# A change to a kernel

A Trainium2 kernel in Tile for eight cores. Each change is traced through the code before it is run; then its result is given, and at the end why.

## The inputs

From the reference program:

~~~python
D_MODEL = 1024
BATCH = 1
SEQ = 2048
DEPTH = 2
N_MIXERS = 2
N_LAYERS_A = (DEPTH + 1) // 2
N_LAYERS_B = DEPTH // 2
MIX_WIDTH = D_MODEL
CONV_WIDTH = 3
CONV_GROUPS = 8
POOL_WINDOWS = (2, 4, 8, 16)
N_POOL_GROUPS = len(POOL_WINDOWS)
POOL_GROUP_DIM = MIX_WIDTH // N_POOL_GROUPS
PLE_DIM = 256
EPS = 1e-6
kernel_name = "hybrid_shortconv_pool_ple_trunk"
_drawn_inputs = setup_float32
def setup_float32(seed: int = 0) -> dict:
    key = jax.random.key(0)
    ks = jax.random.split(key, 16)
    f32 = jnp.float32
    E, D, G = MIX_WIDTH, D_MODEL, POOL_GROUP_DIM
    nrm = lambda k, shape, fan_in: jax.random.normal(k, shape, f32) * (fan_in ** -0.5)
    gain = lambda k, shape: 1.0 + 0.02 * jax.random.normal(k, shape, f32)
    return {
        "x": jax.random.normal(ks[0], (BATCH, SEQ, D), f32),
        "p": jax.random.normal(ks[1], (DEPTH, BATCH, SEQ, PLE_DIM), f32),
        "norm_mix": gain(ks[2], (DEPTH, D)),
        "a_w_in": nrm(ks[3], (N_LAYERS_A, D, 4 * E), D),
        "a_w_conv": nrm(ks[4], (N_LAYERS_A, CONV_WIDTH, E), CONV_WIDTH),
        "a_w_out": nrm(ks[5], (N_LAYERS_A, E, D), E),
        "b_w_in": nrm(ks[6], (N_LAYERS_B, D, 2 * E), D),
        "b_w_grp": nrm(ks[7], (N_LAYERS_B, N_POOL_GROUPS, G, G), G),
        "b_scale": gain(ks[8], (N_LAYERS_B, E)),
        "b_w_out": nrm(ks[9], (N_LAYERS_B, E, D), E),
        "ple_norm": gain(ks[10], (DEPTH, D)),
        "ple_w_gate": nrm(ks[11], (DEPTH, D, D), D),
        "ple_w_proj": nrm(ks[12], (DEPTH, PLE_DIM, D), PLE_DIM),
        "final_norm": gain(ks[13], (D,)),
    }
def setup_float32(seed=0):
    import zlib
    import numpy as np
    out = dict(_drawn_inputs(seed))
    spreads = {}
    factors = {'b_scale': 25.352, 'ple_norm': 29.417, 'final_norm': 7.523}
    for name, (base, spread) in spreads.items():
        noise = np.random.default_rng([zlib.crc32(name.encode()), seed]).standard_normal(out[name].shape)
        drawn = base * np.exp(spread * noise) if base else spread * noise
        out[name] = __import__('jax').numpy.asarray(drawn.astype(out[name].dtype))
    for name, factor in factors.items():
        out[name] = (out[name] * factor).astype(out[name].dtype)
    return out
def setup_inputs():
    return {k: jnp.asarray(v).astype(jnp.bfloat16) for k, v in setup_float32(0).items()}
~~~

## The kernel

This version passes the check below.

~~~python
from contextlib import ExitStack
import numpy as np
import concourse.bass as bass
import concourse.tile as tile
from concourse import mybir
from concourse.libnrt import PhysicalAddress, get_dma_mask_from_physical, logical_to_physical_core_id
from concourse.masks import make_identity
F32 = mybir.dt.float32
BF = mybir.dt.bfloat16
ACT = mybir.ActivationFunctionType
ALU = mybir.AluOpType
P = 128
K = 8
D = 1024
T = 256
EPS = 1e-6
WINDOWS = (2, 4, 8, 16)
RG = [list(range(8))]
def input_shard_spec():
    s = ("core_a", "core_b", "hbm")
    return {
        "x": (None, s, None),
        "p": (None, None, s, None),
    }
def _core_table():
    t = np.zeros((8, 1 + 4 * 16), dtype=np.float32)
    for pid in range(8):
        t[pid, 0] = 0.0 if pid == 0 else 1.0
        for g, w in enumerate(WINDOWS):
            for i in range(16):
                t[pid, 1 + g * 16 + i] = 1.0 / min(pid * T + i + 1, w)
    return t
GROUPS = (range(1, 3), range(3, 6), range(6, 8))
QB = (80, 48)
def span(ranks):
    return slice(ranks.start, ranks[-1] + 1, ranks.step)
def gather_rank0(tc, cc, groups, sems, dst, src):
    relay_sem = sems[0]
    def phys(arm, r):
        return logical_to_physical_core_id(arm.logical - arm.logical % 8 + r, arm.node_id_4)
    for arm in tc.SwitchCoreId([mybir.EngineType.Pool]):
        r = arm.logical % 8
        def mask(a, b):
            return get_dma_mask_from_physical(phys(arm, a), phys(arm, b))
        def count(a, b):
            return bin(mask(a, b)).count("1")
        def put(slot, data, sem, to):
            pa = PhysicalAddress.from_phys(phys(arm, to), node_id=arm.node_id_4)
            cc.remote_dma(dst[:, slot, :], data, remote_sem=sem, pid=pa.pnc, routing_id=pa.rid, dma_engine_mask=mask(r, to))
        def sem_of(slot):
            return [sem for sem, ranks in zip(sems, groups) if slot in ranks][0]
        def via(k):
            return 4 if k == 6 else k
        if r == 0:
            cc.wait_entry_barrier(synchronizes=[dst])
            for sem, ranks in zip(sems, groups):
                cc.wait_inc(sem, sum(count(via(k), 0) for k in ranks), acquire=[dst[:, span(ranks), :]])
        elif via(r) != r:
            put(r, src, relay_sem, via(r))
        else:
            if r == 4:
                cc.wait_entry_barrier(synchronizes=[dst[:, 6, :]])
            put(r, src, sem_of(r), 0)
            if r == 4:
                cc.wait_inc(relay_sem, count(6, 4), acquire=[dst[:, 6, :]])
                put(6, dst[:, 6, :], sem_of(6), 0)
def kernel(tc, ins, outs):
    nc = tc.nc
    out = outs[0].rearrange("b s d -> (b s) d") if len(outs[0].shape) == 3 else outs[0]
    table = nc.inline_tensor(_core_table(), name="core_table")
    pid_s = nc.sync.partition_id()
    pid_v = nc.vector.partition_id()
    prev_v = nc.vector.snap((pid_v + 7) % 8)
    prev_g = nc.gpsimd.snap((nc.gpsimd.partition_id() + 7) % 8)
    with ExitStack() as st:
        _kernel(tc, nc, ins, out, table, pid_s, prev_v, prev_g, st)
def _kernel(tc, nc, ins, out, table, pid_s, prev_v, prev_g, st):
    x, p = ins["x"], ins["p"]
    const = st.enter_context(tc.sbuf_pool(name="const", bufs=1))
    wp = st.enter_context(tc.sbuf_pool(name="wp", bufs=6))
    ap = st.enter_context(tc.sbuf_pool(name="acts", bufs=1))
    tp = st.enter_context(tc.sbuf_pool(name="tmp", bufs=2))
    pp = st.enter_context(tc.psum_pool(name="ps", bufs=6))
    sp = st.enter_context(tc.psum_pool(name="stat", bufs=2))
    st.enter_context(tc.manual_schedule(engines={mybir.EngineType.PE, mybir.EngineType.DVE, mybir.EngineType.Activation, mybir.EngineType.Pool}))
    V, S, G, PE = nc.vector, nc.scalar, nc.gpsimd, nc.tensor
    def a4(name):
        return ap.tile([P, K, T], BF, name=name, tag="a4", bufs=8)
    def k2(name):
        return ap.tile([P, D], BF, name=name, tag="k2", bufs=8)
    def b16(name):
        return tp.tile([P, 2, T], BF, name=name, tag="b16", bufs=6)
    def f32(name):
        return tp.tile([P, 2, T], F32, name=name, tag="f32", bufs=2)
    def psum():
        return pp.tile([P, 512], F32, name="acc")
    def pair(ps):
        return ps[:].rearrange("p (j t) -> p j t", j=2)
    xt = []
    for i in range(2):
        t = k2(f"x{i}")
        t = t[:].rearrange("p (a n) -> p a n", a=2)
        nc.sync.dma_start(out=t, in_=x[0, :, i * 512 : (i + 1) * 512].rearrange("(a q) n -> q a n", a=2))
        xt.append(t)
    vrowa = const.tile([16, P], BF, name="vrowa")
    S.dma_start(out=vrowa[:], in_=ins["norm_mix"].rearrange("l (k p) -> (l k) p", p=P))
    ones = const.tile([P, 512], BF, name="ones")
    V.memset(ones[:], 1.0)
    half = const.tile([P, 2], F32, name="half")
    V.memset(half[:], -0.5)
    inv = const.tile([P, 1], BF, name="inv")
    V.memset(inv[:], 1.0 / D)
    warm = const.tile([P, 2], BF, name="warm")
    S.activation(out=warm[:], in_=half[:], func=ACT.Sigmoid)
    ident = const.tile([P, P], BF, name="ident")
    make_identity(nc, ident[:])
    vrow = const.tile([56, P], BF, name="vrow")
    G.dma_start(out=vrow[0:16, :], in_=ins["ple_norm"].rearrange("l (k p) -> (l k) p", p=P))
    G.dma_start(out=vrow[16:40, :], in_=ins["a_w_conv"].rearrange("a c (k p) -> (a c k) p", p=P))
    G.dma_start(out=vrow[40:48, :], in_=ins["b_scale"].rearrange("a (k p) -> (a k) p", p=P))
    G.dma_start(out=vrow[48:56, :], in_=ins["final_norm"].rearrange("(k p) -> k p", p=P))
    ctab = const.tile([P, 65], F32, name="ctab")
    G.dma_start(out=ctab[:], in_=table[bass.ds(G.partition_id(), 1), :].broadcast_to([P, 65]))
    def wunit(src, c0, name, step=4):
        t = wp.tile([P, K, D], BF, name="w", tag="w")
        v = src.rearrange("(k q) n -> q k n", q=P)
        for h in range(2):
            for kk in range(0, K, step):
                nc.sync.dma_start(
                    out=t[:, kk : kk + step, h * 512 : h * 512 + 512],
                    in_=v[:, kk : kk + step, c0 + h * 512 : c0 + h * 512 + 512],
                )
        return t
    def wproj(l):
        t = wp.tile([P, 2, D], BF, name="wsmall", bufs=3)
        nc.sync.dma_start(out=t[:], in_=ins["ple_w_proj"][l].rearrange("(k q) n -> q k n", q=P))
        return t
    w_in = ins["a_w_in"][0]
    wc = wunit(w_in, D, "c", step=2)
    wv = wunit(w_in, 2 * D, "v")
    ptok = []
    for l in range(2):
        t = ap.tile([P, 2, 256], BF, name=f"ptok{l}")
        nc.sync.dma_start(out=t[:], in_=p[l, 0].rearrange("(a q) e -> q a e", q=P))
        ptok.append(t)
    wb = wunit(w_in, 0, "b")
    wz = wunit(w_in, 3 * D, "z")
    wpj0 = wproj(0)
    wo = wunit(ins["a_w_out"][0], 0, "oa")
    wg0 = wunit(ins["ple_w_gate"][0], 0, "g0")
    wu = wunit(ins["b_w_in"][0], 0, "u")
    wpj1 = wproj(1)
    wz2 = wunit(ins["b_w_in"][0], D, "z2")
    wgrp = wp.tile([P, 4, 2, 256], BF, name="wsmall", bufs=3)
    nc.sync.dma_start(out=wgrp[:], in_=ins["b_w_grp"][0].rearrange("g (k q) n -> q g k n", q=P))
    wob = wunit(ins["b_w_out"][0], 0, "ob")
    wg1 = wunit(ins["ple_w_gate"][1], 0, "g1")
    fg = const.tile([P, D], BF, name="fg")
    nc.sync.dma_start(out=fg[:], in_=ins["final_norm"].rearrange("(o d) -> o d", o=1).broadcast_to([P, D]))
    def dummies(n):
        ps = sp.tile([P, 512], F32, name="stat")
        for _ in range(n):
            PE.matmul(ps[:], lhsT=ones[:, 0:P], rhs=ones[:], start=True, stop=True)
    def kouter(w, act, prs, hook=None):
        tl = [psum() for _ in prs]
        for k in range(K):
            for i, pr in enumerate(prs):
                for j in range(2):
                    m = 2 * pr + j
                    PE.matmul(tl[i][:, j * T : (j + 1) * T], lhsT=w[:, k, m * P : (m + 1) * P], rhs=act[:, k, :], start=(k == 0 and j == 0), stop=(k == K - 1), skip_group_check=True)
            if hook and k in hook:
                hook[k]()
        return tl
    def mouter(w, act, pr, hook=None):
        ps = psum()
        for j in range(2):
            if j and hook:
                hook()
            m = 2 * pr + j
            for k in range(K):
                PE.matmul(ps[:, j * T : (j + 1) * T], lhsT=w[:, k, m * P : (m + 1) * P], rhs=act[:, k, :], start=(k == 0 and j == 0), stop=(k == K - 1), skip_group_check=True)
        return ps
    def phase(w, act, epi):
        for pr in range(4):
            epi(pr, mouter(w, act, pr))
    def rpow(ms, n, name, q=P):
        me = tp.tile([P, 2], F32, name=name + "m")
        V.tensor_scalar(out=me[0:q, 0:n], in0=ms, scalar1=EPS, scalar2=None, op0=ALU.add)
        r = tp.tile([P, 2], F32, name=name)
        G.tensor_tensor(out=r[0:q, 0:n], in0=me[0:q, 0:n], in1=half[0:q, 0:n], op=ALU.pow)
        return r
    def diag(r):
        dg = []
        for a in range(2):
            t = tp.tile([P, P], BF, name="dg")
            V.tensor_scalar(out=t[:], in0=ident[:], scalar1=r[:, a : a + 1], scalar2=None, op0=ALU.mult)
            dg.append(t)
        return dg
    def rbcast(dg, stat, name):
        for a in range(2):
            PE.matmul(stat[:, a * P : (a + 1) * P], lhsT=ones[:, 0:P], rhs=dg[a][:], start=(a == 0), stop=True, skip_group_check=True)
        R = ap.tile([P, T], BF, name=name)
        S.copy(out=R[:], in_=stat[:, 0:T])
        return R
    def stats(sq, stat, halves=(0, 1)):
        for i, k in enumerate(range(K)):
            for a in halves:
                PE.matmul(stat[:, 256 + a : 257 + a], lhsT=sq[:, k, a * P : (a + 1) * P], rhs=inv[:], start=(k == 0 and a == halves[0]), stop=(k == K - 1), skip_group_check=True)
    def scale_w(E, w, g, k, h=None):
        sl = slice(0, D) if h is None else slice(h * 512, h * 512 + 512)
        if E is S:
            S.activation(out=w[:, k, sl], in_=w[:, k, sl], func=ACT.Copy, scale=col(g, k))
        else:
            E.tensor_scalar(out=w[:, k, sl], in0=w[:, k, sl], scalar1=col(g, k), scalar2=None, op0=ALU.mult)
    def bc(R):
        return R[:].unsqueeze(1).broadcast_to([P, 2, T])
    dummies(4)
    vps = pp.tile([P, 16], BF, name="acc")
    vecm = const.tile([P, 16], F32, name="vecm")
    xtp = [pp.tile([P, 4, T], BF, name="acc") for _ in range(2)]
    ssx = const.tile([P, 4], F32, name="ssx")
    PE.transpose(vps[:], vrowa[:], ident[0:16, 0:16])
    V.tensor_copy(vecm[:], vps[:])
    for i in range(2):
        for k in range(4):
            for a in range(2):
                PE.transpose(xtp[i][:, k, a * P : (a + 1) * P], xt[i][:, a, k * P : (k + 1) * P], ident[:])
        for a in range(2):
            sq = tp.tile([P, 512], BF, name="sqx", tag="f32", bufs=2)
            S.activation(out=sq[:], in_=xt[i][:, a, :], func=ACT.Square, scale=1.0 / 32, accum_out=ssx[:, 2 * i + a : 2 * i + a + 1])
    h = ap.tile([P, K, T], BF, name="h")
    xg = a4("xg")
    for k, n in ((0, 1), (1, 1), (2, 2), (4, 2), (6, 2)):
        V.tensor_tensor(
            out=xg[:, k : k + n, :], in0=xtp[k // 4][:, k % 4 : k % 4 + n, :],
            in1=vecm[:, k : k + n].unsqueeze(2).broadcast_to([P, n, T]), op=ALU.mult,
        )
    msx = const.tile([P, 2], F32, name="msx")
    G.tensor_tensor(out=msx[:], in0=ssx[:, 0:2], in1=ssx[:, 2:4], op=ALU.add)
    G.tensor_scalar(out=msx[:], in0=msx[:], scalar1=EPS, scalar2=None, op0=ALU.add)
    rx = tp.tile([P, 2], F32, name="rx")
    G.tensor_tensor(out=rx[:], in0=msx[:], in1=half[:], op=ALU.pow)
    dgx = diag(rx)
    for i in range(2):
        S.copy(out=h[:, i * 4 : i * 4 + 4, :], in_=xtp[i][:])
    vec = const.tile([P, 56], F32, name="vec")
    def col(i, k):
        if i < 2:
            return vecm[:, i * 8 + k : i * 8 + k + 1]
        return vec[:, (i - 2) * 8 + k : (i - 2) * 8 + k + 1]
    GM0, GM1, GP0, GP1, CW, SC = 0, 1, 2, 3, 4, 7
    statx = sp.tile([P, 512], F32, name="stat")
    ev = {}
    def cr():
        ev["R"] = rbcast(dgx, statx, "Rx")
    c_sb = a4("c_sb")
    xn = a4("xn")
    R2 = ap.tile([P, T], F32, name="R2")
    g1 = kouter(wc, xg, (0, 1), {6: cr})
    Rx = ev["R"]
    V.tensor_tensor(out=R2[:], in0=Rx[:], in1=Rx[:], op=ALU.mult)
    def epi_c(pr, ps):
        V.tensor_tensor(out=c_sb[:, 2 * pr : 2 * pr + 2, :], in0=pair(ps), in1=bc(R2), op=ALU.mult)
    epi_c(0, g1[0])
    epi_c(1, g1[1])
    for pr in range(4):
        V.tensor_tensor(out=xn[:, 2 * pr : 2 * pr + 2, :], in0=xg[:, 2 * pr : 2 * pr + 2, :], in1=bc(Rx), op=ALU.mult)
    g2 = kouter(wc, xg, (2, 3))
    epi_c(2, g2[0])
    epi_c(3, g2[1])
    vps = pp.tile([P, 56], BF, name="acc")
    PE.transpose(vps[:], vrow[:], ident[0:56, 0:56])
    S.copy(out=vec[:], in_=vps[:])
    dgain = k2("dgain")[:].rearrange("p (k c) -> p k c", k=K)
    for k in range(K):
        S.activation(out=dgain[:, k, :], in_=ident[:], func=ACT.Copy, scale=vec[:, 48 + k : 49 + k])
    idm = const.tile([P, P], BF, name="idm")
    V.tensor_scalar(out=idm[:], in0=ident[:], scalar1=1.0 / D, scalar2=None, op0=ALU.mult)
    r1q = const.tile([P, 1], F32, name="r1q")
    meq = const.tile([P, 2], F32, name="meq")
    V.memset(meq[:], 1.0)
    cv = ap.tile([P, K, T + 2], BF, name="cv", tag="halo")
    cvx = ap.tile([P, K, 2], BF, name="cvx")
    cve = ap.tile([P, 8, K, 2], BF, name="cve")
    def epi_v(pr, ps):
        V.tensor_tensor(out=cv[:, 2 * pr : 2 * pr + 2, 2:], in0=pair(ps), in1=c_sb[:, 2 * pr : 2 * pr + 2, :], op=ALU.mult)
    yc = a4("yc")
    def conv(pr):
        for m in (2 * pr, 2 * pr + 1):
            t0 = tp.tile([P, T], F32, name="cw0", tag="cw", bufs=4)
            S.activation(out=t0[:, 2:], in_=cv[:, m, 4:], func=ACT.Copy, scale=col(CW + 2, m))
            t1 = tp.tile([P, T], F32, name="cw1", tag="cw", bufs=4)
            V.scalar_tensor_tensor(out=t1[:, 2:], in0=cv[:, m, 3 : T + 1], scalar=col(CW + 1, m), in1=t0[:, 2:], op0=ALU.mult, op1=ALU.add)
            V.scalar_tensor_tensor(out=yc[:, m, 2:], in0=cv[:, m, 2:T], scalar=col(CW, m), in1=t1[:, 2:], op0=ALU.mult, op1=ALU.add)
    epi_v(0, mouter(wv, xg, 0))
    epi_v(1, mouter(wv, xg, 1))
    conv(0)
    epi_v(2, mouter(wv, xg, 2))
    conv(1)
    epi_v(3, mouter(wv, xg, 3))
    V.tensor_copy(cvx[:], cv[:, :, T : T + 2])
    with tc.collective(replica_groups=RG, shared_outs=[cve[:]], sems=1) as cc:
        inc = cc.remote_dma_broadcast_einops(
            cve[:].rearrange("p r k t -> p r (k t)"), cvx[:].rearrange("p k t -> p (k t)"), remote_sem=cc.sems[0], repeat="R p f -> S p R f"
        )
        cc.wait_inc(cc.sems[0], inc, acquire=[cve[:]])
    G.tensor_scalar(
        out=cv[:, :, 0:2], in0=cve[:, bass.ds(prev_g, 1), :, :].rearrange("p r k t -> p (r k) t"),
        scalar1=ctab[:, 0:1], scalar2=None, op0=ALU.mult,
    )
    acc2 = None
    for i in range(3):
        t = ap.tile([P, K, 2], F32, name=f"cfix{i}")
        G.tensor_tensor(
            out=t[:], in0=cv[:, :, i : i + 2], in1=vec[:, (CW - 2 + i) * 8 : (CW - 1 + i) * 8].unsqueeze(2).broadcast_to([P, K, 2]), op=ALU.mult
        )
        if acc2 is not None:
            G.tensor_tensor(out=t[:], in0=t[:], in1=acc2[:], op=ALU.add)
        acc2 = t
    G.tensor_copy(yc[:, :, 0:2], acc2[:])
    H = 16
    ue = ap.tile([P, 8, K, H], BF, name="ue")
    ex = ExitStack()
    cu = ex.enter_context(tc.collective(replica_groups=RG, shared_outs=[ue[:]], sems=1))
    pT = []
    for l in range(2):
        t = ap.tile([P, 2, T], BF, name=f"pT{l}")
        ps = pp.tile([P, 2, T], BF, name="acc")
        for e in range(2):
            for a in range(2):
                PE.transpose(ps[:, e, a * P : (a + 1) * P], ptok[l][:, a, e * P : (e + 1) * P], ident[:])
        S.copy(out=t[:], in_=ps[:])
        pT.append(t)
    bsb = a4("bsb")
    def epi_b(pr, ps):
        S.copy(out=bsb[:, 2 * pr : 2 * pr + 2, :], in_=pair(ps))
    epi_b(0, mouter(wb, xn, 0))
    conv(2)
    epi_b(1, mouter(wb, xn, 1))
    conv(3)
    epi_b(2, mouter(wb, xn, 2))
    epi_b(3, mouter(wb, xn, 3))
    y = yc
    for pr in range(4):
        sl = slice(2 * pr, 2 * pr + 2)
        V.tensor_tensor(out=y[:, sl, :], in0=yc[:, sl, :], in1=bsb[:, sl, :], op=ALU.mult)
    ma = y
    def epi_z(pr, ps):
        sl = slice(2 * pr, 2 * pr + 2)
        sg = b16("sg")
        S.activation(out=sg[:], in_=pair(ps), func=ACT.Sigmoid)
        zy = b16("zy")
        V.tensor_tensor(out=zy[:], in0=pair(ps), in1=y[:, sl, :], op=ALU.mult)
        V.tensor_tensor(out=ma[:, sl, :], in0=sg[:], in1=zy[:], op=ALU.mult)
    phase(wz, xn, epi_z)
    pj0 = a4("pj0")
    for pr in range(4):
        ps = psum()
        for j in range(2):
            m = 2 * pr + j
            for e in range(2):
                PE.matmul(ps[:, j * T : (j + 1) * T], lhsT=wpj0[:, e, m * P : (m + 1) * P], rhs=pT[0][:, e, :], start=(e == 0 and j == 0), stop=(e == 1), skip_group_check=True)
        S.copy(out=pj0[:, 2 * pr : 2 * pr + 2, :], in_=pair(ps))
    for k in range(4):
        scale_w(S, wg0, GP0, k)
    pid_a = S.partition_id()
    for k in (4, 5):
        scale_w(V, wg0, GP0, k)
    for k in (6, 7):
        scale_w(G, wg0, GP0, k)
    sq0 = a4("sq0")
    def epi_oa(pr, ps):
        sl = slice(2 * pr, 2 * pr + 2)
        V.tensor_tensor(out=h[:, sl, :], in0=pair(ps), in1=h[:, sl, :], op=ALU.add)
        S.activation(out=sq0[:, sl, :], in_=h[:, sl, :], func=ACT.Square)
    g1 = kouter(wo, ma, (0, 1))
    epi_oa(0, g1[0])
    epi_oa(1, g1[1])
    for pr in (2, 3):
        epi_oa(pr, mouter(wo, ma, pr))
    hbw = ap.tile([P, K * T + P - QB[1]], BF, name="hb", tag="a4", bufs=8)
    V.memset(hbw[:, K * T :], 0.0)
    hb = hbw[:, 0 : K * T].rearrange("p (k t) -> p k t", k=K)
    sq1 = a4("sq1")
    for k in (0, 1, 2):
        scale_w(V, wu, GM1, k)
    for k in (3, 4):
        scale_w(S, wu, GM1, k)
    def norm_first(w, act, sq, name, k_stat):
        stat = sp.tile([P, 512], F32, name="stat")
        g1 = kouter(w, act, (0, 1), {k_stat: lambda: stats(sq, stat)})
        dg = diag(rpow(stat[:, 256:258], 2, "r"))
        ev = {}
        def f():
            ev["R"] = rbcast(dg, stat, name)
        if k_stat < 5:
            f()
            g2 = [mouter(w, act, 2), mouter(w, act, 3)]
        else:
            g2 = [mouter(w, act, 2, f), mouter(w, act, 3)]
        return g1 + g2, ev["R"]
    gt, R0 = norm_first(wg0, h, sq0, "R0", 3)
    for k in (5, 6, 7):
        scale_w(G, wu, GM1, k)
    gts, gss = {}, {}
    def gate_t(pr):
        gts[pr] = f32("gt")
        V.tensor_tensor(out=gts[pr][:], in0=pair(gt[pr]), in1=bc(R0), op=ALU.mult)
        gss[pr] = b16("gs")
        S.activation(out=gss[pr][:], in_=gts[pr][:], func=ACT.Sigmoid)
    gate_t(0)
    for pr in range(4):
        if pr < 3:
            gate_t(pr + 1)
        sl = slice(2 * pr, 2 * pr + 2)
        q = b16("gq")
        V.tensor_tensor(out=q[:], in0=gss[pr][:], in1=pj0[:, sl, :], op=ALU.mult)
        V.tensor_tensor(out=hb[:, sl, :], in0=q[:], in1=h[:, sl, :], op=ALU.add)
        S.activation(out=sq1[:, sl, :], in_=hb[:, sl, :], func=ACT.Square)
    u = ap.tile([P, K, H + T], BF, name="u", tag="halo")
    ux = ap.tile([P, K, H], BF, name="ux")
    for k in (0, 1):
        scale_w(S, wz2, GM1, k)
    for k in (4, 5, 6, 7):
        scale_w(V, wz2, GM1, k)
    ut, R1 = norm_first(wu, hb, sq1, "R1", 6)
    for k in (2, 3):
        scale_w(S, wz2, GM1, k)
    def epi_u(pr):
        V.tensor_tensor(out=u[:, 2 * pr : 2 * pr + 2, H:], in0=pair(ut[pr]), in1=bc(R1), op=ALU.mult)
    d = a4("d")
    hn1 = a4("hn1")
    def win_sum(E, g):
        w = WINDOWS[g]
        cur = u[:, 2 * g : 2 * g + 2, H:]
        sh, n = 1, T
        while sh < w:
            nxt = tp.tile([P, 2, T], F32, name=f"win{sh}", tag="win" if E is V else "winp", bufs=2 if E is V else 3)
            E.tensor_tensor(out=nxt[:, :, 0 : n - sh], in0=cur[:, :, sh:n], in1=cur[:, :, 0 : n - sh], op=ALU.add)
            cur = nxt
            n -= sh
            sh *= 2
        return cur
    def win_mean(g, cur):
        w = WINDOWS[g]
        sl = slice(2 * g, 2 * g + 2)
        V.scalar_tensor_tensor(out=d[:, sl, H:], in0=cur[:, :, H - w + 1 : T - w + 1], scalar=1.0 / w, in1=u[:, sl, 2 * H :], op0=ALU.mult, op1=ALU.subtract)
    epi_u(0)
    epi_u(1)
    for pr in range(4):
        sl = slice(2 * pr, 2 * pr + 2)
        V.tensor_tensor(out=hn1[:, sl, :], in0=hb[:, sl, :], in1=bc(R1), op=ALU.mult)
    cur1 = win_sum(G, 1)
    epi_u(2)
    epi_u(3)
    V.tensor_copy(ux[:], u[:, :, T:])
    inc = cu.remote_dma_broadcast_einops(
        ue[:].rearrange("p r k t -> p r (k t)"), ux[:].rearrange("p k t -> p (k t)"), remote_sem=cu.sems[0], repeat="R p f -> S p R f"
    )
    cu.wait_inc(cu.sems[0], inc, acquire=[ue[:]])
    ex.close()
    cur2 = win_sum(G, 2)
    pj1 = k2("pj1")
    for n in range(2):
        ps = psum()
        for e in range(2):
            PE.matmul(ps[:], lhsT=pT[1][:, e, 0:P], rhs=wpj1[:, e, n * 512 : (n + 1) * 512], start=(e == 0), stop=(e == 1))
        S.copy(out=pj1[:, n * 512 : (n + 1) * 512], in_=ps[:])
    pjb_t = k2("pjb")
    pjb = pjb_t[:].rearrange("p (m t) -> p m t", m=K)
    for i in range(2):
        ps = psum()
        for j in range(4):
            m = 4 * i + j
            for e in range(2):
                PE.matmul(ps[:, j * P : (j + 1) * P], lhsT=wpj1[:, e, m * P : (m + 1) * P], rhs=pT[1][:, e, P:], start=(e == 0 and j == 0), stop=(e == 1), skip_group_check=True)
        S.copy(out=pjb[:, 4 * i : 4 * i + 4, :], in_=ps[:].rearrange("p (j t) -> p j t", j=4))
    szb = a4("szb")
    def epi_z2(pr, ps, later=False):
        sg = b16("sg2")
        S.activation(out=sg[:], in_=pair(ps), func=ACT.Sigmoid)
        zs = b16("zs")
        for j in range(2):
            S.activation(out=zs[:, j, :], in_=ps[:, j * T : (j + 1) * T], func=ACT.Copy, scale=col(SC, 2 * pr + j))
        def f():
            V.tensor_tensor(out=szb[:, 2 * pr : 2 * pr + 2, :], in0=sg[:], in1=zs[:], op=ALU.mult)
        if later:
            return f
        f()
    win_mean(0, win_sum(V, 0))
    win_mean(3, win_sum(V, 3))
    epi_z2(0, mouter(wz2, hn1, 0))
    V.tensor_scalar(
        out=u[:, :, 0:H], in0=ue[:, bass.ds(prev_v, 1), :, :].rearrange("p r k t -> p (r k) t"),
        scalar1=ctab[:, 0:1], scalar2=None, op0=ALU.mult,
    )
    cur, n = u, 2 * H
    em = ap.tile([P, K, H], F32, name="em")
    for g, w in enumerate(WINDOWS):
        sh = w // 2
        e = ap.tile([P, K, 2 * H], F32, name=f"edge{g}", tag="edge", bufs=2)
        V.tensor_tensor(out=e[:, 2 * g :, 0 : n - sh], in0=cur[:, 2 * g :, sh:n], in1=cur[:, 2 * g :, 0 : n - sh], op=ALU.add)
        cur = e
        n -= sh
        V.tensor_tensor(
            out=em[:, 2 * g : 2 * g + 2, :], in0=e[:, 2 * g : 2 * g + 2, n - H : n],
            in1=ctab[:, 1 + 16 * g : 17 + 16 * g].unsqueeze(1).broadcast_to([P, 2, H]), op=ALU.mult,
        )
    V.tensor_tensor(out=d[:, :, 0:H], in0=em[:], in1=u[:, :, H : 2 * H], op=ALU.subtract)
    win_mean(1, cur1)
    epi_z2(1, mouter(wz2, hn1, 1))
    win_mean(2, cur2)
    epi_z2(2, mouter(wz2, hn1, 2))
    last_z = epi_z2(3, mouter(wz2, hn1, 3), True)
    for k in (0, 1, 2):
        scale_w(S, wg1, GP1, k)
    for k in (5, 6, 7):
        scale_w(G, wg1, GP1, k)
    mb = a4("mb")
    for g in range(4):
        ps = psum()
        for j in range(2):
            for k in range(2):
                PE.matmul(ps[:, j * T : (j + 1) * T], lhsT=wgrp[:, g, k, j * P : (j + 1) * P], rhs=d[:, 2 * g + k, :], start=(k == 0 and j == 0), stop=(k == 1), skip_group_check=True)
        if g == 2:
            last_z()
        V.tensor_tensor(out=mb[:, 2 * g : 2 * g + 2, :], in0=pair(ps), in1=szb[:, 2 * g : 2 * g + 2, :], op=ALU.mult)
    for k in (3, 4):
        scale_w(V, wg1, GP1, k)
    sq2 = a4("sq2")
    oea = wp.tile([P, 8, D], BF, name="oea", tag="w")
    oeb = [wp.tile([P, 8, D], BF, name=f"oeb{b}", tag="w") for b in range(2)]
    ova = out.rearrange("(r a q) n -> a q r n", a=2, q=P)[0]
    ovt = out.rearrange("(r t) n -> t r n", t=T)
    ta = slice(0, P)
    def store(groups, dst, got, own, q, pid):
        q.dma_start(out=dst[:, 0, :], in_=own, cond=pid == 0)
        for ranks in groups:
            nc.sync.dma_start(out=dst[:, span(ranks), :], in_=got[:, span(ranks), :], cond=pid_s == 0)
    def ob_mm(ps, j, m, k, ts, first):
        n = ts.stop - ts.start
        PE.matmul(ps[:, j * n : (j + 1) * n], lhsT=wob[:, k, m * P : (m + 1) * P], rhs=mb[:, k, ts], start=first, stop=(k == K - 1), skip_group_check=True)
    def ob_epi(m, nm, ps, ts, sq=False):
        n = ts.stop - ts.start
        sl = slice(m, m + nm)
        V.tensor_tensor(out=hb[:, sl, ts], in0=ps[:, 0 : nm * n].rearrange("p (j t) -> p j t", j=nm), in1=hb[:, sl, ts], op=ALU.add)
        if sq:
            S.activation(out=sq2[:, sl, ts], in_=hb[:, sl, ts], func=ACT.Square)
    def ob_group(m, nm, ts, hook=None):
        ps = psum()
        for j in range(nm):
            for k in range(K):
                ob_mm(ps, j, m + j, k, ts, k == 0 and j == 0)
            if j == 0 and hook:
                hook()
        return ps
    LO, HI, ALL = range(4), range(4, 8), range(8)
    qw = sq2[:, :, P:]
    V.memset(qw[:, :, QB[1] :], 0.0)
    class Part:
        def __init__(self, b):
            self.b = b
            self.n = n = QB[b]
            self.tb = slice(b * QB[0], b * QB[0] + n)
            self.ts = slice(P + self.tb.start, P + self.tb.stop)
            self.rows = slice(0, n)
            self.op, self.o, self.sg = None, None, {}
            self.nb = 2 if b else 4
        def win(self, k):
            return hbw[:, k * T + self.ts.start : k * T + self.ts.start + P]
        def mm(self, ms, ks):
            n = self.n
            if ks[0] == 0 and ms[0] == 0:
                self.gp = [psum() for _ in range(8 // self.nb)]
            for m in ms:
                j = m % self.nb
                for k in ks:
                    PE.matmul(self.gp[m // self.nb][:, j * n : (j + 1) * n], lhsT=wg1[:, k, m * P : (m + 1) * P], rhs=hb[:, k, self.ts], start=(k == 0 and j == 0), stop=(k == K - 1), skip_group_check=True)
        def gram(self, ks):
            if ks[0] == 0:
                self.stat = sp.tile([P, 512], F32, name="stat")
            for k in ks:
                PE.matmul(self.stat[:, 256 : 256 + self.n], lhsT=self.win(k), rhs=hb[:, k, self.ts], start=(k == 0), stop=(k == K - 1), skip_group_check=True)
        def mean(self, c):
            w = self.rows
            junk = tp.tile([P, self.n], BF, name="junkq", bufs=1)
            V.scalar_tensor_tensor(out=junk[w, :], in0=self.stat[w, 256 : 256 + self.n], scalar=EPS * D, in1=idm[w, w], op0=ALU.add, op1=ALU.mult, accum_out=meq[w, c : c + 1])
        def rpow(self, r):
            self.mean(0)
            G.tensor_tensor(out=r[self.rows, 0:1], in0=meq[self.rows, 0:1], in1=half[self.rows, 0:1], op=ALU.pow)
        def rdiag(self, r):
            w = self.rows
            self.dg = tp.tile([P, self.n], BF, name="dgq")
            V.tensor_scalar(out=self.dg[w, :], in0=ident[w, w], scalar1=r[w, 0:1], scalar2=None, op0=ALU.mult)
        def rmm(self):
            PE.matmul(self.stat[:, 0 : self.n], lhsT=ones[self.rows, 0:P], rhs=self.dg[self.rows, :], start=True, stop=True, skip_group_check=True)
        def rcopy(self):
            self.Rb = tp.tile([P, self.n], BF, name="Rq")
            V.tensor_copy(self.Rb[:], self.stat[:, 0 : self.n])
        def scale_t(self, m, nm):
            n = self.n
            t = tp.tile([P, nm, n], F32, name="tq", **(dict(tag="cw", bufs=4) if self.b else dict(tag="f32", bufs=2)))
            j = m % self.nb
            V.tensor_tensor(out=t[:], in0=self.gp[m // self.nb][:, j * n : (j + nm) * n].rearrange("p (j t) -> p j t", j=nm), in1=self.Rb[:].unsqueeze(1).broadcast_to([P, nm, n]), op=ALU.mult)
            self.sg[m] = qw[:, m : m + nm, 0:n] if self.b else tp.tile([P, nm, n], BF, name="sgq", tag="b16", bufs=6)[:]
            S.activation(out=self.sg[m], in_=t[:], func=ACT.Sigmoid)
        def gate(self, m, n):
            V.tensor_tensor(out=self.sg[m], in0=self.sg[m], in1=pjb[:, m : m + n, self.tb], op=ALU.mult)
        def add(self, m, n):
            sl = slice(m, m + n)
            V.tensor_tensor(out=hb[:, sl, self.ts], in0=self.sg[m], in1=hb[:, sl, self.ts], op=ALU.add)
        def turn(self, ks):
            if self.op is None:
                self.op = [psum(), psum()]
            for k in ks:
                PE.matmul(self.op[k // 4][:, k % 4 * P : (k % 4 + 1) * P], lhsT=self.win(k), rhs=dgain[:, k, :], start=(k % 4 == 0), stop=True, skip_group_check=True)
        def double(self):
            self.h2 = tp.tile([P, K, self.n], BF, name="h2", tag="f32", bufs=2)
            V.tensor_scalar(out=self.h2[:], in0=hb[:, :, self.ts], scalar1=2.0, scalar2=None, op0=ALU.mult)
        def gram_q(self, ks):
            for k in ks:
                for rhs in (self.h2[:, k, :], qw[:, k, 0 : self.n]):
                    PE.matmul(self.stat[:, 256 : 256 + self.n], lhsT=qw[:, k, :], rhs=rhs, start=False, stop=(k == K - 1), skip_group_check=True)
        def turn_q(self, ks):
            for k in ks:
                PE.matmul(self.op[k // 4][:, k % 4 * P : (k % 4 + 1) * P], lhsT=qw[:, k, :], rhs=dgain[:, k, :], start=False, stop=True, skip_group_check=True)
        def norm3(self):
            self.r = tp.tile([P, 1], F32, name="r3q")
            self.rpow(self.r)
        def scale_o(self, c, n, eng):
            if self.o is None:
                self.o = k2(f"ob{self.b}")
            w = self.rows
            src, dst = self.op[c // 512][w, c % 512 : c % 512 + n], self.o[w, c : c + n]
            if eng is S:
                S.activation(out=dst, in_=src, func=ACT.Copy, scale=self.r[w, 0:1])
            else:
                V.tensor_scalar(out=dst, in0=src, scalar1=self.r[w, 0:1], scalar2=None, op0=ALU.mult)
        def send(self, cc, groups, sems):
            dst, src = oeb[self.b][self.rows, :, :], self.o[self.rows, :]
            gather_rank0(tc, cc, groups, sems, dst, src)
            store(groups, ovt[self.ts], dst, src, *((S, pid_a) if self.b else (nc.sync, pid_s)))
    with tc.collective(replica_groups=RG, shared_outs=[oea[:], oeb[0][:], oeb[1][:]], sems=9) as cc:
        tl = [psum() for _ in range(2)]
        for k in range(K):
            for pr in range(2):
                for j in range(2):
                    ob_mm(tl[pr], j, 2 * pr + j, k, ta, k == 0 and j == 0)
        ob_epi(0, 2, tl[0], ta, True)
        ob_epi(2, 2, tl[1], ta, True)
        ob_epi(4, 2, ob_group(4, 2, ta), ta, True)
        ob_epi(6, 2, ob_group(6, 2, ta), ta, True)
        stat = sp.tile([P, 512], F32, name="stat")
        gp = [psum() for _ in range(2)]
        htp = pp.tile([P, D], BF, name="acc")
        for i in range(2):
            for k in range(K):
                PE.matmul(gp[i][:], lhsT=hb[:, k, ta], rhs=wg1[:, k, i * 512 : (i + 1) * 512], start=(k == 0), stop=(k == K - 1))
                if i == 0 and k == 6:
                    stats(sq2, stat, (0,))
            for k in range(4 * i, 4 * i + 4):
                PE.transpose(htp[:, k * P : (k + 1) * P], hb[:, k, ta], ident[:])
        r1 = rpow(stat[:, 256:257], 1, "r1")
        h3, hf, oa = k2("h3"), k2("hf"), k2("oa")
        ssa = ap.tile([P, 4], F32, name="ssa")
        sga = []
        for i in range(2):
            t = tp.tile([P, 512], BF, name="s1", tag="b16", bufs=6)
            S.activation(out=t[:], in_=gp[i][:], func=ACT.Sigmoid, scale=r1[:, 0:1])
            sga.append(t)
        for i in range(2):
            sl = slice(i * 512, i * 512 + 512)
            q = tp.tile([P, 512], BF, name="q1", tag="b16", bufs=6)
            V.tensor_tensor(out=q[:], in0=sga[i][:], in1=pj1[:, sl], op=ALU.mult)
            V.tensor_tensor(out=h3[:, sl], in0=htp[:, sl], in1=q[:], op=ALU.add)
            j = tp.tile([P, 512], BF, name="junk", tag="b16", bufs=6)
            S.activation(out=j[:], in_=h3[:, sl], func=ACT.Square, scale=1.0 / 32, accum_out=ssa[:, i : i + 1])
            if i == 0:
                G.tensor_tensor(out=hf[:, sl], in0=h3[:, sl], in1=fg[:, sl], op=ALU.mult)
        B1, B2 = Part(0), Part(1)
        ob_epi(0, 4, ob_group(0, 4, B1.ts), B1.ts)
        V.tensor_tensor(out=hf[:, 512:], in0=h3[:, 512:], in1=fg[:, 512:], op=ALU.mult)
        V.tensor_scalar(out=ssa[:, 3:4], in0=ssa[:, 0:1], scalar1=ssa[:, 1:2], scalar2=EPS, op0=ALU.add, op1=ALU.add)
        r3 = tp.tile([P, 2], F32, name="r3")
        G.tensor_tensor(out=r3[:, 0:1], in0=ssa[:, 3:4], in1=half[:, 0:1], op=ALU.pow)
        ob_epi(4, 4, ob_group(4, 4, B1.ts), B1.ts)
        B1.mm(range(0, 5), LO)
        B1.gram(ALL)
        B1.rpow(r1q)
        for i in range(2):
            sl = slice(i * 512, i * 512 + 512)
            V.tensor_scalar(out=oa[:, sl], in0=hf[:, sl], scalar1=r3[:, 0:1], scalar2=None, op0=ALU.mult)
        gather_rank0(tc, cc, GROUPS, cc.sems[0:3], oea[:], oa[:])
        store(GROUPS, ova, oea[:], oa[:], nc.sync, pid_s)
        B1.mm(range(5, 8), LO)
        B1.mm(LO, HI)
        B1.rdiag(r1q)
        B1.mm(range(4, 7), HI)
        B1.rmm()
        B1.rcopy()
        B1.mm(range(7, 8), HI)
        ps = ob_group(0, 4, B2.ts)
        B1.scale_t(0, 4)
        B1.scale_t(4, 4)
        B1.gate(0, 4)
        ob_epi(0, 4, ps, B2.ts)
        B1.gate(4, 4)
        ps = ob_group(4, 4, B2.ts)
        ob_epi(4, 4, ps, B2.ts)
        B1.add(0, 4)
        B1.add(4, 4)
        B2.mm(LO, LO)
        B2.gram(ALL)
        B2.mean(1)
        B1.gram(ALL)
        B1.mean(0)
        B1.r = tp.tile([P, 2], F32, name="r3q")
        G.tensor_tensor(out=B1.r[B1.rows, :], in0=meq[B1.rows, :], in1=half[B1.rows, 0:1].broadcast_to([QB[0], 2]), op=ALU.pow)
        B2.double()
        B2.rdiag(B1.r[:, 1:2])
        B1.turn(ALL)
        B1.scale_o(768, 256, V)
        B2.mm(range(4, 8), LO)
        B2.mm(range(0, 2), HI)
        B2.rmm()
        B2.rcopy()
        B2.mm(range(2, 8), HI)
        B1.scale_o(0, 512, S)
        B1.scale_o(512, 256, S)
        B1.send(cc, GROUPS, cc.sems[3:6])
        for m in (0, 2, 4, 6):
            B2.scale_t(m, 2)
        B2.gram(ALL)
        B2.turn(range(0, 5))
        for m in (0, 2, 4, 6):
            B2.gate(m, 2)
            B2.gram_q(range(m, m + 2))
        B2.norm3()
        B2.turn(range(5, 8))
        B2.turn_q(LO)
        B2.turn_q(HI)
        B2.scale_o(0, 512, V)
        B2.scale_o(512, 512, S)
        B2.send(cc, GROUPS, cc.sems[6:9])
~~~

## The check

Each version is built for the chip and then run in the instruction-level simulator with its race detector on. The run must end, and the outputs must be finite and agree with the reference within bounds. A version can fail by a data race, a semaphore race, a deadlock, NaN or inf, wrong values, a read of memory that it has not written, or a refusal by the build. The simulator fills memory that was never written with NaN and refuses most reads of bytes that still belong to an earlier tile. Tile gives a tile its slot at its first write; tiles of one tag take their slots in the order in which the code first writes them, while other ready work may be reordered; a deadlock over slots is found when the kernel is built.

## Change 1, to the kernel above

~~~diff
--- before.py
+++ after.py
@@ -34,7 +34,7 @@
 QB = (80, 48)
 def span(ranks):
     return slice(ranks.start, ranks[-1] + 1, ranks.step)
-def gather_rank0(tc, cc, groups, sems, dst, src):
+def gather_rank0(tc, cc, groups, sems, dst, src, steps=("send", "relay")):
     relay_sem = sems[0]
     def phys(arm, r):
         return logical_to_physical_core_id(arm.logical - arm.logical % 8 + r, arm.node_id_4)
@@ -51,19 +51,19 @@
             return [sem for sem, ranks in zip(sems, groups) if slot in ranks][0]
         def via(k):
             return 4 if k == 6 else k
-        if r == 0:
-            cc.wait_entry_barrier(synchronizes=[dst])
-            for sem, ranks in zip(sems, groups):
-                cc.wait_inc(sem, sum(count(via(k), 0) for k in ranks), acquire=[dst[:, span(ranks), :]])
-        elif via(r) != r:
-            put(r, src, relay_sem, via(r))
-        else:
-            if r == 4:
-                cc.wait_entry_barrier(synchronizes=[dst[:, 6, :]])
-            put(r, src, sem_of(r), 0)
-            if r == 4:
-                cc.wait_inc(relay_sem, count(6, 4), acquire=[dst[:, 6, :]])
-                put(6, dst[:, 6, :], sem_of(6), 0)
+        if "send" in steps:
+            if r == 0:
+                cc.wait_entry_barrier(synchronizes=[dst])
+                for sem, ranks in zip(sems, groups):
+                    cc.wait_inc(sem, sum(count(via(k), 0) for k in ranks), acquire=[dst[:, span(ranks), :]])
+            elif via(r) != r:
+                put(r, src, relay_sem, via(r))
+            else:
+                put(r, src, sem_of(r), 0)
+        if "relay" in steps and r == 4:
+            cc.wait_entry_barrier(synchronizes=[dst[:, 6, :]])
+            cc.wait_inc(relay_sem, count(6, 4), acquire=[dst[:, 6, :]])
+            put(6, dst[:, 6, :], sem_of(6), 0)
 def kernel(tc, ins, outs):
     nc = tc.nc
     out = outs[0].rearrange("b s d -> (b s) d") if len(outs[0].shape) == 3 else outs[0]
@@ -277,8 +277,6 @@
     idm = const.tile([P, P], BF, name="idm")
     V.tensor_scalar(out=idm[:], in0=ident[:], scalar1=1.0 / D, scalar2=None, op0=ALU.mult)
     r1q = const.tile([P, 1], F32, name="r1q")
-    meq = const.tile([P, 2], F32, name="meq")
-    V.memset(meq[:], 1.0)
     cv = ap.tile([P, K, T + 2], BF, name="cv", tag="halo")
     cvx = ap.tile([P, K, 2], BF, name="cvx")
     cve = ap.tile([P, 8, K, 2], BF, name="cve")
@@ -581,13 +579,12 @@
                 self.stat = sp.tile([P, 512], F32, name="stat")
             for k in ks:
                 PE.matmul(self.stat[:, 256 : 256 + self.n], lhsT=self.win(k), rhs=hb[:, k, self.ts], start=(k == 0), stop=(k == K - 1), skip_group_check=True)
-        def mean(self, c):
+        def rpow(self, r):
             w = self.rows
             junk = tp.tile([P, self.n], BF, name="junkq", bufs=1)
-            V.scalar_tensor_tensor(out=junk[w, :], in0=self.stat[w, 256 : 256 + self.n], scalar=EPS * D, in1=idm[w, w], op0=ALU.add, op1=ALU.mult, accum_out=meq[w, c : c + 1])
-        def rpow(self, r):
-            self.mean(0)
-            G.tensor_tensor(out=r[self.rows, 0:1], in0=meq[self.rows, 0:1], in1=half[self.rows, 0:1], op=ALU.pow)
+            me = tp.tile([P, 1], F32, name="rqm")
+            V.scalar_tensor_tensor(out=junk[w, :], in0=self.stat[w, 256 : 256 + self.n], scalar=EPS * D, in1=idm[w, w], op0=ALU.add, op1=ALU.mult, accum_out=me[w, 0:1])
+            G.tensor_tensor(out=r[w, 0:1], in0=me[w, 0:1], in1=half[w, 0:1], op=ALU.pow)
         def rdiag(self, r):
             w = self.rows
             self.dg = tp.tile([P, self.n], BF, name="dgq")
@@ -684,26 +681,26 @@
         r3 = tp.tile([P, 2], F32, name="r3")
         G.tensor_tensor(out=r3[:, 0:1], in0=ssa[:, 3:4], in1=half[:, 0:1], op=ALU.pow)
         ob_epi(4, 4, ob_group(4, 4, B1.ts), B1.ts)
-        B1.mm(range(0, 5), LO)
-        B1.gram(ALL)
-        B1.rpow(r1q)
         for i in range(2):
             sl = slice(i * 512, i * 512 + 512)
             V.tensor_scalar(out=oa[:, sl], in0=hf[:, sl], scalar1=r3[:, 0:1], scalar2=None, op0=ALU.mult)
-        gather_rank0(tc, cc, GROUPS, cc.sems[0:3], oea[:], oa[:])
+        gather_rank0(tc, cc, GROUPS, cc.sems[0:3], oea[:], oa[:], ("send",))
+        B1.mm(range(0, 4), LO)
+        B1.gram(ALL)
+        B1.rpow(r1q)
+        gather_rank0(tc, cc, GROUPS, cc.sems[0:3], oea[:], oa[:], ("relay",))
         store(GROUPS, ova, oea[:], oa[:], nc.sync, pid_s)
-        B1.mm(range(5, 8), LO)
         B1.mm(LO, HI)
         B1.rdiag(r1q)
-        B1.mm(range(4, 7), HI)
         B1.rmm()
         B1.rcopy()
-        B1.mm(range(7, 8), HI)
+        B1.mm(HI, LO)
+        B1.mm(HI, HI)
         ps = ob_group(0, 4, B2.ts)
         B1.scale_t(0, 4)
         B1.scale_t(4, 4)
+        ob_epi(0, 4, ps, B2.ts)
         B1.gate(0, 4)
-        ob_epi(0, 4, ps, B2.ts)
         B1.gate(4, 4)
         ps = ob_group(4, 4, B2.ts)
         ob_epi(4, 4, ps, B2.ts)
@@ -711,19 +708,17 @@
         B1.add(4, 4)
         B2.mm(LO, LO)
         B2.gram(ALL)
-        B2.mean(1)
+        B2.rpow(r1q)
         B1.gram(ALL)
-        B1.mean(0)
-        B1.r = tp.tile([P, 2], F32, name="r3q")
-        G.tensor_tensor(out=B1.r[B1.rows, :], in0=meq[B1.rows, :], in1=half[B1.rows, 0:1].broadcast_to([QB[0], 2]), op=ALU.pow)
+        B1.norm3()
+        B2.rdiag(r1q)
         B2.double()
-        B2.rdiag(B1.r[:, 1:2])
         B1.turn(ALL)
-        B1.scale_o(768, 256, V)
         B2.mm(range(4, 8), LO)
-        B2.mm(range(0, 2), HI)
         B2.rmm()
         B2.rcopy()
+        B1.scale_o(768, 256, V)
+        B2.mm(range(0, 2), HI)
         B2.mm(range(2, 8), HI)
         B1.scale_o(0, 512, S)
         B1.scale_o(512, 256, S)
~~~

### Trace

1. Hunks in order.
 - `gather_rank0` gains `steps`. The send arms and the core 4 relay become separate `if` blocks, and core 4's `wait_entry_barrier` now follows its `put(r, src, sem_of(r), 0)`.
 - `meq` and its memset go.
 - `mean` goes. `rpow` gets its own `me` tile (new tag `rqm`, [P,1] F32, two slots).
 - The first gather is split around B1's gram and `rpow`. B1's gate matmuls are regrouped as LO/LO, LO/HI, HI/LO, HI/HI.
 - B2's first `ob_epi` moves ahead of `B1.gate(0, 4)`.
 - `B2.mean(1)` and the joint pow become `B2.rpow(r1q)` and `B1.norm3()`. `B2.rdiag` reads `r1q`, and `B1.scale_o(768, 256, V)` comes after `B2.rcopy()`.

2. Does every rank still send once? First gather, `("send",)`:
 - Core 0 waits on three semaphores.
 - Core 6 has `via(6)=4` and puts into core 4 on `relay_sem`.
 - Cores 1, 2, 3, 4, 5 and 7 put to core 0.
 Then `("relay",)` acts only for r == 4: it waits `count(6, 4)` and puts slot 6 with `sem_of(6)`, which is `sems[2]`. Core 0 waits on groups {1,2}, {3,4,5} and {6,7}, with rank 6 counted as `count(4, 0)`, matching the relay's mask. On core 4, `sems[0]` is raised by core 6 alone; on core 0 it is raised by ranks 1 and 2 only. No wait has gained a second source. `B1.send` and `B2.send` use the default and run both blocks.

3. Is a put before core 4's entry barrier new in kind? Within the unchanged collective, cores 1, 2, 3, 5, 6 and 7 put with no explicit barrier call. Core 4 itself, in its second gather on the same `cc`, called the barrier after earlier puts. The call names `dst[:, 6, :]`, while the early put reads `src` and writes core 0's slot 4. The barrier still precedes `wait_inc(relay_sem, ..., acquire=[dst[:, 6, :]])` and the forwarding read of slot 6. That read is therefore behind the full count. How the builder lowers the barrier is not among the printed lines.

4. Does the split close a cycle between cores? Core 0's Pool waits for slot 6 before it runs its own B1 pow. Slot 6 needs core 4's Pool to pass `G.tensor_tensor(out=r[w, 0:1], ...)`, which needs core 4's STT on V, which needs core 4's `B1.gram(ALL)` on PE. That gram reads `hb`, after both B1 `ob_epi` calls, none of which needs Pool or core 0. Before the send, `oa` needs `r3`, whose pow is earlier on Pool. Core 4 proceeds, the relay goes, core 0 is released. No edge leads back from core 0 to core 4. On the other cores the relay arm is empty.

5. B1's gate accumulation. `mm(range(0, 4), LO)` has `ks[0] == 0 and ms[0] == 0`, so both `gp` tiles are made there.
 - m=0, k=0 starts bank gp[0]; m=1..3 write disjoint 80-column ranges without start. By the Trainium skill's page on PSUM they overwrite where bits are clear.
 - `mm(LO, HI)` completes k=4..7 in gp[0].
 - `mm(HI, LO)` has ms[0]=4, so nothing is reallocated; m=4, j=0, k=0 starts gp[1] alone, and m=5..7 follow.
 - `mm(HI, HI)` ends with m=7, k=7.
 All 64 (m, k) pairs occur once. The last column is 320, inside the 512 of a bank.

6. Does an interleaved start break `stat`? B1's gram fills columns 256:336 and the STT reads them; only then does `rmm` start at columns 0:80 of that bank. It clears bits, not data, and nothing accumulates there afterwards. B2's first `stat` behaves alike with 48 columns. Each `gram` call takes a new stat tile, with two slots: B1#1, B2#1, B1#2 (after B1's `rcopy`), B2#2 (after B2's `rcopy`, since that gram is later). The release always precedes the need.

7. Accumulator slots, six of them. First writes run B1.gp0, gp1, two `ob_group` tiles, B2.gp0, gp1, B1.op0, op1, B2.gp2, gp3. Does moving `scale_o(768, ...)` behind `B2.rcopy()` make PE wait on V? `rcopy` needs `rmm`, which sits behind `B2.mm(range(4, 8), LO)`, which writes gp2 and gp3. Live then are B2.gp0, gp1, op0 and op1: four, plus two makes six. B1.gp and the `ob_group` tiles were freed by `scale_t` and `ob_epi`, earlier on V. There is no cycle. Later `B2.turn` takes two tiles after all three B1 `scale_o` calls.

8. New names and operands. `me` is written by `accum_out=me[w, 0:1]` and read at the same rows: 0:80 for B1, 0:48 for B2. Four uses in two slots; the third waits on the first pow, which is earlier. The STT has one PSUM tensor (`self.stat`) and one SBUF tensor (`idm`), so the one-PSUM-input rule holds. The pow on Pool touches only SBUF. No remaining line names `meq` or `mean`.

9. Is `r1q` overwritten too soon? `B1.rpow(r1q)` writes rows 0:80 and `B1.rdiag(r1q)` reads them. `B2.rpow(r1q)` writes rows 0:48 later in the code, and Tile tracks that write after read. `B2.rdiag(r1q)` then reads rows 0:48. `B1.norm3()` writes its own `r3q`, which `scale_o` reads as `self.r[w, 0:1]`; `B2.norm3` takes the second slot. The values match the former joint pow.

10. The moved `ob_epi(0, 4, ps, B2.ts)` writes B2's columns of `hb`, disjoint from `sg` and from B1's columns. Its PE producer is already issued. `B2.double()` takes an `f32` slot after both B1 `tq` tiles, freed by sigmoids issued before it. It still reads `hb` before B2's own gate.

11. Space, at 32-byte padding per partition. `wp` is 98304+12288=110592. `acts` is 34048 (a4) + 16384 (k2) + 20480 (the rest) = 70912. `tmp` was 26336. `const` was 4896. That was 212736 against about 212,800. `rqm` adds 64 and `meq` removes 32, giving 212768, which fits with little left. Unpadded, the change is zero.

12. Weighing. No unordered access, unmatched count or slot cycle was found. The riskiest new access is core 4 forwarding slot 6 in a separate switch after an intervening Pool pow. It is closed by `cc.wait_inc(relay_sem, count(6, 4), acquire=[dst[:, 6, :]])` directly before the put. The residual doubts are the builder's handling of the later barrier and of empty switch arms, and the narrow space margin. The forecast is a pass.

Verdict before the run: it passes the check (chance of passing: 84 in 100).

### Result

The version failed with a semaphore race.

~~~text
concourse.bass_interp.WorkerRaceCondition: Worker process crashed during simulation: 5 (exit code 1)
Worker 5 raised bass_rust.SemaphoreRace: core 6 (I-1467) increments semaphore 103:collective_2_88 from 32 to 48 and is ordered neither after SP (I-18779)'s wait for it >= 32 nor after Pool (I-5915) (incremented it to 32), which that wait counted: on hardware it may land first and be what that wait saw instead.
~~~

## Trying a fix

Core 6 increments semaphore 103 from 32 to 48, unordered against SP's wait for 32 and Pool's increment to 32. Rank 6 puts only to core 4, on `relay_sem`, so that is likely core 4's `sems[0]`, each count being 16. The change splits one switch in two. In the first, core 0 announces 16 + 16 on `sems[0]` and core 4 nothing, so the join pads core 4 to 32. The relay's `cc.wait_inc(relay_sem, ...)` in the second switch then makes 48. SP's wait for slots 1 and 2 in `store` counts only the pad, which core 6's 16 may precede. Step 2 missed the pad as a second source. One repair is to announce the 16 before the first join. The declaration and its barrier can move there, while the forwarding put stays late. The default calls use one switch.

~~~diff
--- before.py
+++ after.py
@@ -61,7 +61,8 @@
             else:
                 put(r, src, sem_of(r), 0)
+                if r == 4:
+                    cc.wait_entry_barrier(synchronizes=[dst[:, 6, :]])
+                    cc.wait_inc(relay_sem, count(6, 4), acquire=[dst[:, 6, :]])
         if "relay" in steps and r == 4:
-            cc.wait_entry_barrier(synchronizes=[dst[:, 6, :]])
-            cc.wait_inc(relay_sem, count(6, 4), acquire=[dst[:, 6, :]])
             put(6, dst[:, 6, :], sem_of(6), 0)
 def kernel(tc, ins, outs):
~~~

Core 4 now announces 16 in the first switch and the join pads 16 more, so the total is 32 everywhere. The late put and SP both come after that join and wait for 32, which counts core 6's increment and the pad. The second switch announces nothing. Space and semaphore counts stay the same. Remaining risks are the acquired slot's state crossing into a second switch and a fault hidden behind this race, so a pass is likely but not certain. Chance of passing: 82 in 100.

The patched version passed the check.

The pass confirms that declaring slot 6's count in the `("send",)` switch removes the race; it does not prove the padding at the join, which is unprinted, and the patched version was not run on a chip. The late `put(6, ...)` keeps its place behind B1's pow. Given up is the late position of core 4's barrier and declaration, both still after its own put. That each count is 16 rests on unprinted masks. No other printed call splits its steps.

## Why change 1 failed

The deciding rule, settled from the tools' source and not visible in the printed code, is that arms of one switch may announce different totals on a semaphore and the join pads the smaller ones up to the largest. A count announced in a later switch comes on top of the pad. Before the change all arms stood in one switch, so core 4's relay count was part of the padded total.

The relay's own wait covered the full sum, so it could not pass without core 6's data, and core 4's store has `cond=pid_s == 0`. On a chip the reported pair would do no damage, since that store is not made on core 4. That clears core 4 only. On core 0 the store is made, and there the pad of the second join could, together with one rank's count, satisfy SP's wait for ranks 1 and 2 before the other rank's data has landed, unless the pad is ordered after both counts; nothing printed shows that order.

The trace in hindsight. Step 2 went wrong: "On core 4, `sems[0]` is raised by core 6 alone" and "No wait has gained a second source" count remote puts only. Its "on core 0 it is raised by ranks 1 and 2 only" is false for the same reason: the join of the second switch pads core 0's `sems[0]` by the `count(6, 4)` that arm 4 announces there. In the patched version the second switch announces nothing, so that pad is gone too.

The printed code holds the clue. `wait_inc(sem, ...)` for `sems[0]` in arm 0 and `wait_inc(relay_sem, ...)` in arm 4 use one slot, and the two calls put them in two switches.

Step 4 also errs with "Core 0's Pool waits for slot 6 before it runs its own B1 pow". By default `wait_inc` holds no engine; later accesses to the acquired slots wait. Its conclusion of no cycle stands. Step 12 inherited the miss by naming the forwarding put as the riskiest access, although that put does wait for the full count. Step 11's "Unpadded, the change is zero" leaves out that the `r3q` tiles shrink from two columns to one, which saves 8 bytes unpadded over two slots and nothing padded.

To carry over. When one switch over cores is split into two that announce counts on the same semaphore, total each core's count after each join, pads included, and check whether a remote increment or a pad that belongs to the second is ordered neither after a wait of the first nor after the increments which that wait counts.
